# A change to a kernel

A Trainium2 kernel in raw Bass. Each change is traced through the code before it is run; then its result is given, and at the end why.

## The inputs

From the reference program:

~~~python
D_MODEL = 1024
BATCH = 1
SEQ = 512
DEPTH = 1
N_META = 16
EPS = 1e-6
DA_HEADS = 4
DA_HEAD_DIM = 64
DA_V_DIM = 2 * DA_HEAD_DIM
DA_WIDTH = DA_HEADS * DA_V_DIM
ROPE_THETA = 500000.0
ROPE_DIM = DA_HEAD_DIM // 4
Q_BLOCK = 128
GLA_HEADS = 4
GLA_DK = 64
GLA_DV = 128
GLA_WIDTH = GLA_HEADS * GLA_DV
GLA_GATE_RANK = 16
GLA_TAU = 16.0
GLA_CHUNK = 64
MIX_WIDTH = DA_WIDTH + GLA_WIDTH
IN_SIZES = (DA_HEADS * 2 * DA_HEAD_DIM, DA_HEADS * 2 * DA_HEAD_DIM, DA_WIDTH, GLA_HEADS * GLA_DK, GLA_HEADS * GLA_DK, GLA_WIDTH, GLA_WIDTH, GLA_GATE_RANK, GLA_GATE_RANK)
IN_WIDTH = sum(IN_SIZES)
PEER_HEADS = 8
PEER_NKEYS = 128
PEER_EXPERTS = PEER_NKEYS * PEER_NKEYS
PEER_KEY_DIM = 128
PEER_TOPK = 16
PEER_BLOCK = 256
POOL_WINDOWS = (2, 4, 8, 16)
N_POOL_GROUPS = 4
D_POOL = D_MODEL // 2
POOL_GROUP = D_POOL // N_POOL_GROUPS
N_HEADS = 8
D_LAT = D_MODEL // 8
N_IDX_HEADS = 8
D_IDX = 32
INDEX_SCALE = (N_IDX_HEADS ** -0.5) * (D_IDX ** -0.5)
ATTN_SCALE = D_LAT ** -0.5
def setup_inputs(seed=0):
    out = dict(first_inputs(seed))
    for name, value in second_inputs(seed + 1).items():
        if name != "x":
            out[name + "_2"] = value
    return out
def setup_inputs(seed=0):
    import zlib
    import numpy as np
    out = dict(_drawn_inputs(seed))
    spreads = {}
    factors = {'gla_norm_w': 2.697, 'b_gate_2': 8.0, 'kv_norm_g_2': 3.579}
    for name, (base, spread) in spreads.items():
        noise = np.random.default_rng([zlib.crc32(name.encode()), seed]).standard_normal(out[name].shape)
        drawn = base * np.exp(spread * noise) if base else spread * noise
        out[name] = jnp.asarray(drawn.astype(out[name].dtype))
    for name, factor in factors.items():
        out[name] = (out[name] * factor).astype(out[name].dtype)
    return out
~~~

## The kernel

This version passes the check below. Parts that the changes do not touch are left out, as marked.

~~~python
import collections
import itertools
import math
from contextlib import ExitStack
import numpy as np
import concourse.bass as bass
from concourse import mybir
F32 = mybir.dt.float32
F32R = mybir.dt.float32r
BF16 = mybir.dt.bfloat16
U32 = mybir.dt.uint32
ALU = mybir.AluOpType
ACT = mybir.ActivationFunctionType
AX = mybir.AxisListType
P = 128
# ... lines 16 to 18 left out
NT = T // P
META = 16
TM = META + T
# ... lines 22 to 29 left out
DA_HEADS, DA_DIM, DA_V = 4, 64, 128
# ... lines 31 to 36 left out
CONSTS = {}
def _const_layout():
    at = 0
    for name, width in (("ident", P), ("causal", P), ("causal_fill", P), ("iota", P), ("sum_f", P + 2),
# ... lines 41 to 47 left out
def const_table():
# ... lines 49 to 57 left out
    put("ident", np.eye(P, dtype=np.float32))
# ... lines 59 to 79 left out
class Chain:
# ... lines 81 to 90 left out
    def end_loop(self, turns):
        assert self.n - self.start == self.per_turn, (self.n - self.start, self.per_turn)
        self.n = self.start + self.per_turn * turns
        self.turn = None
SEMAPHORES = []
class Scope:
# ... lines 97 to 100 left out
    def sem(self, name):
        sem = self.nc.alloc_semaphore(f"{self.name}_{name}")
# ... lines 103 to 106 left out
class WeightRing:
# ... lines 108 to 127 left out
    def round_hi(self, act, n, slot, turn, width=BANK, rows=SLAB):
        act.wait_ge(self.landed[slot], (turn + 1) * 16)
        act.wait_ge(self.slot_free, n + 1)
        act.activation(self.hi[:, slot, :rows, :width], self.raw[:, slot, :rows, :width], ACT.Copy)\
# ... lines 132 to 148 left out
class Gemm:
    def __init__(self, s, ring, bank, name="", banks=NBANK):
        self.ring, self.bank, self.banks = ring, bank, banks
        self.tile_done, self.bank_free = s.sem(name + "tile_done"), s.sem(name + "bank_free")
        self.slab0, self.tile0 = ring.next, 0
    def plan(self, blocks, turns=1):
# ... lines 155 to 164 left out
        if turns > 1:
# ... lines 166 to 169 left out
        self.slab0 += turns * per[0]
        self.tile0 += turns * per[1]
# ... lines 172 to 225 left out
    def take(self, eng, b, use, turn=0):
# ... lines 227 to 256 left out
    def on_vector(self, dve, chain, use, front=None):
# ... lines 258 to 272 left out
class NormColumns:
    def __init__(self, s, rows, meta, gain_col, hi, lo, ident, bank, xs=None, junk=None,
# ... lines 275 to 278 left out
        self.meta, self.gain, self.hi, self.lo, self.ident, self.bank = meta, gain_col, hi, lo, ident, bank
# ... lines 280 to 288 left out
    def on_scalar(self, act, ready, between=None, after_1=None):
# ... lines 290 to 294 left out
        for k in range(KD):
            act.wait_ge(self.turned, k + 1)
            act.activation(self.hi[:, k, self.cols], self.bank[:, (k + self.turn) % NBANK, :], ACT.Copy,
# ... lines 298 to 330 left out
    def on_tensor(self, pe):
        def turn_token(t, k):
            last = pe.transpose(self.bank[:, (k + self.turn) % NBANK, t * P:(t + 1) * P],
                                self.xs[:, t, k * P:(k + 1) * P], self.ident)
            if t == NT - 1:
                last.then_inc(self.turned, 1)
        def turn_meta(b):
            for k in range(KD):
                last = pe.transpose(self.bank[:, b, k * META:(k + 1) * META],
                                    self.xs[0:META, NT, k * P:(k + 1) * P], self.ident[0:META, 0:META])
# ... lines 341 to 356 left out
def phase_project_1(nc, bank, const, io, life):
    with ExitStack() as ctx:
# ... lines 359 to 379 left out
        S = {n: s.sem(n) for n in names}
        lam_in, lam_prod, lam_sum, lam = (L[n] for n in ("lam_in", "lam_prod", "lam_sum", "lam"))
        ident = const[:, CONSTS["ident"][0]:CONSTS["ident"][1]]
        with ExitStack() as first:
            f = Scope(nc, first, "pn")
            h, junk = f.sb("h", [P, NT + 1, D]), f.sb("junk", [P, D])
            norm = NormColumns(f, h[:, 0:NT, :], h[0:META, NT, :], gain, xh, xl, ident, bank, xs=h, junk=junk,
# ... lines 387 to 455 left out
        def _(act):
# ... lines 457 to 475 left out
            for g in range(4):
                act.wait_ge(S["b_done"], g + 1)
                at_end = CHUNK - 1 if g < 2 else 0
                act.activation(ends[:, g, :], bank[:, SIDE + 1 + g % 2, :]
                               .rearrange("p (c i) -> p c i", i=CHUNK)[:, :, at_end], ACT.Copy)
# ... lines 481 to 491 left out
            for g in range(4):
                act.wait_ge(S["k_turned"], g + 1)
                act.activation(ksT[g].rearrange("p t c -> p (t c)"), bank[:, SIDE + 1 + g % 2, :], ACT.Copy)\
                    .then_inc(S["k_taken"], 1)
            act.wait_ge(S["k_turned"], 5)
            act.activation(kmT[:, :], bank[0:META, SIDE + 1, 0:GK], ACT.Copy).then_inc(S["k_taken"], 1)
            act.wait_ge(S["decayed"], 1)
            for i in range(4):
                round_to(v_b["slab0"] + i + 2)
                if i == 0:
                    act.wait_ge(S["kv_done"], 1)
                    for m in range(2):
                        last = act.activation(st[:, m, 0, :], bank[:, SIDE, m * GLA_DV:(m + 1) * GLA_DV], ACT.Copy,
                                              scale=decay_m[:, m:m + 1])
                    last.then_inc(S["kv_taken"], 1)
                for n in (2 * i, 2 * i + 1):
                    d, cp, half = chunk_units[n]
                    act.wait_ge(S["kv_done"], n + 2)
                    for j in range(2):
                        for m in range(2):
# ... lines 512 to 515 left out
                            last = act.activation(st[:, g, to, :],
                                                  bank[:, SIDE + (n + 1) % 3, (j * 2 + m) * GLA_DV:(j * 2 + m + 1) * GLA_DV],
                                                  ACT.Copy, scale=decay[:, g, ch:ch + 1])
# ... lines 519 to 525 left out
        def _(pe):
# ... lines 527 to 563 left out
            for g in range(4):
# ... lines 565 to 567 left out
                for t in range(NT):
                    last = pe.transpose(bank[:, SIDE + 1 + g % 2, t * P:(t + 1) * P], ks[:, g, t * P:(t + 1) * P], ident)
# ... lines 570 to 572 left out
            for m in range(2):
                last = pe.transpose(bank[0:META, SIDE + 1, m * P:(m + 1) * P], km[:, m, :], ident)
# ... lines 575 to 750 left out
            dve.sem_inc(S["states"], 1)
            def take_output(u):
                t, hp = u // 2, u % 2
                dve.wait_ge(S["o_done"], u + 1)
                out = L["mix_g"][:, t, :].rearrange("p (m hp v) -> p m hp v", m=2, hp=2)[:, :, hp, :]
                dve.tensor_copy(out, bank[:, SIDE + u % 3, 0:2 * GLA_DV].rearrange("p (m v) -> p m v", m=2))\
                    .then_inc(S["o_taken"], 1)
            for u in range(4):
                take_output(u)
            take(gr_b)
            dve.wait_ge(S["lam_landed"], 16 * 4)
            dve.wait_ge(S["norm_w_landed"], 16)
            for n in range(2):
                chain(dve.tensor_tensor(lam_prod[:, n, :], lam_in[:, 2 * n, :], lam_in[:, 2 * n + 1, :], ALU.mult))
            dve.tensor_reduce(lam_sum[:, :], lam_prod[:, :, :], AX.X, ALU.add).then_inc(S["lam_done"], 1)
            for u in range(4, 8):
                take_output(u)
            dve.wait_ge(S["lam_exp"], 1)
            chain(dve.tensor_tensor(lam[:, 0:1], lam[:, 1:2], lam[:, 0:1], ALU.subtract))
            chain(dve.tensor_scalar(lam[:, 0:1], lam[:, 0:1], -LAM_INIT, None, ALU.add))
def first_slab(i):
    return (i + KD // 2 // SLAB) % (KD // SLAB)
def phase_diff_attention(nc, bank, const, io, life):
    with ExitStack() as ctx:
        s = Scope(nc, ctx, "da")
        q, k, km, v, vm, mix, mix_g, gr = (life[n] for n in ("q", "k", "k_m", "v", "v_m", "mix", "mix_g", "gr"))
        qT = s.sb("qT", [P, DA_HEADS, T])
        kT = s.sb("kT", [P, DA_HEADS, TM])
        norm_w, sq, lam = life["norm_w"], s.sb("sq", [P, NT * GLA_HEADS, GLA_DV]), life["lam"]
        ss, root = s.sb("ss", [P, NT * GLA_HEADS]), s.sb("root", [P, NT * GLA_HEADS])
        p = s.sb("p", [P, 2, 2, TM])
        a = s.sb("a", [P, 2, TM])
        aT = s.sb("aT", [P, 2, T])
        aTm = s.sb("aTm", [META, 2, P])
        nmax, total, inv = s.sb("nmax", [P, 4]), s.sb("total", [P, 4]), s.sb("inv", [P, 4])
        q_ready, k_ready = s.sem("q_ready"), s.sem("k_ready")
        squared, mean, rooted = s.sem("squared"), s.sem("mean"), s.sem("rooted")
        q_turned, k_turned = s.sem("q_turned"), s.sem("k_turned")
        scored, maxed, exped, pair_done = s.sem("scored"), s.sem("maxed"), s.sem("exped"), s.sem("pair_done")
        diffed, a_turned, aT_ready = s.sem("diffed"), s.sem("a_turned"), s.sem("aT_ready")
        o_done, o_taken = s.sem("o_done"), s.sem("o_taken")
        vec, own_squared = s.sem("vector_steps"), s.sem("own_squared")
        ident = const[:, CONSTS["ident"][0]:CONSTS["ident"][1]]
        turns = [(hd, t) for hd in range(DA_HEADS) for t in range(NT)]
        def pair(r, c):
            return 2 * c
        def scores_of(r, c):
            return bank[:, pair(r, c):pair(r, c) + 2, :].rearrange("p b n -> p (b n)")[:, 0:TM]
        O_BANK, M_BANK, W_BANK = 4, 5, 6
        LINEAR_FROM = 4
        block = s.block()
        ring, out_ss = life["ring"], life["out_ss"]
        @block.sync
        def _(sp):
            for n in range(SLOTS):
                ring.load(sp, n, n, weight_slab(io["w_out"], first_slab(n), 0))
        @block.gpsimd
        def _(pool):
            ring.open_raw(pool)
            for n in range(SLOTS - 1):
                ring.take_lo(pool, n, n)
        @block.scalar
        def _(act):
            for hd in range(DA_HEADS):
                act.wait_ge(q_turned, hd + 1)
                act.activation(qT[:, hd, :], bank[:, hd, :], ACT.Copy, scale=DA_DIM ** -0.5).then_inc(q_ready, 1)
            act.activation(sq[:, :, :].rearrange("p (t h) v -> p t h v", t=NT),
                           mix_g[:, :, :].rearrange("p t (h v) -> p t h v", h=GLA_HEADS), ACT.Square)\
                .then_inc(squared, 1)
            for r in range(len(turns) + 5):
                if r >= 5:
                    hd, t = turns[r - 5]
                    act.wait_ge(o_taken, r - 4)
                    act.activation(sq[:, 0, :], mix[:, t, hd * DA_V:(hd + 1) * DA_V], ACT.Square,
                                   accum_out=out_ss[:, t * DA_HEADS + hd:t * DA_HEADS + hd + 1]).then_inc(own_squared, 1)
                    act.wait_ge(own_squared, r - 4)
                if 6 <= r < 6 + SLOTS - 1:
                    ring.round_hi(act, r - 6, r - 6, 0)
                if 3 <= r < len(turns) + 3:
                    e = r - 3
# ... lines 831 to 837 stand in the diff
                    act.activation(root[:, :], ss[:, :], ACT.Sqrt).then_inc(rooted, 1)
                if r < len(turns):
                    for c in range(2):
                        u = 2 * r + c
                        act.wait_ge(maxed, u + 1)
                        if r >= 2:
                            act.wait_ge(diffed, r - 1)
                        act.activation(p[:, r % 2, c, :], scores_of(r, c), ACT.Exp,
                                       bias=nmax[:, u % 4:u % 4 + 1], accum_out=total[:, u % 4:u % 4 + 1])\
                            .then_inc(exped, 1)
        @block.tensor
        def _(pe):
            def columns(b, hd, src, turned):
                for t in range(NT):
                    last = pe.transpose(bank[:, b, t * P:(t + 1) * P], src[:, t, hd * P:(hd + 1) * P], ident)
                last.then_inc(turned, 1)
            ring.open_slots(pe)
            for hd in range(DA_HEADS):
                columns(hd, hd, q, q_turned)
                columns(DA_HEADS + hd, hd, k, k_turned)
            pe.wait_ge(q_ready, 1)
            for hd in range(DA_HEADS):
                last = pe.transpose(bank[:, 0, hd * META:(hd + 1) * META], km[:, hd * P:(hd + 1) * P],
                                    ident[0:META, 0:META])
            last.then_inc(k_turned, 1)
            pe.wait_ge(q_ready, DA_HEADS)
            pe.wait_ge(k_ready, DA_HEADS + 1)
            def score(r, c):
                hd, t = turns[r]
                u = 2 * r + c
                if r:
                    pe.wait_ge(exped, u - 1)
                cc = slice(c * DA_DIM, (c + 1) * DA_DIM)
                b = pair(r, c)
                pe.matmul(bank[:, b, :], qT[cc, hd, t * P:(t + 1) * P], kT[cc, hd, 0:BANK],
                          start=True, stop=True)
                pe.matmul(bank[:, b + 1, 0:TM - BANK], qT[cc, hd, t * P:(t + 1) * P],
# ... lines 875 to 882 stand in the diff
                last.then_inc(a_turned, 1)
            def weigh_values(e):
                hd = turns[e][0]
                pe.wait_ge(aT_ready, e + 1)
                if e:
                    pe.wait_ge(o_taken, e)
                o = bank[:, O_BANK, 0:DA_V]
                pe.matmul(o, aTm[:, e % 2, :], vm[:, hd * DA_V:(hd + 1) * DA_V], start=True, stop=False)
                for kt in range(NT):
                    last = pe.matmul(o, aT[:, e % 2, kt * P:(kt + 1) * P],
                                     v[:, kt, hd * DA_V:(hd + 1) * DA_V], start=False, stop=kt == NT - 1)
                last.then_inc(o_done, 1)
# ... lines 895 to 906 stand in the diff
            for hd in range(DA_HEADS):
                dve.wait_ge(k_turned, hd + 1)
                dve.tensor_copy(kT[:, hd, META:TM], bank[:, DA_HEADS + hd, :]).then_inc(k_ready, 1)
            dve.wait_ge(k_turned, DA_HEADS + 1)
            dve.tensor_copy(kT[:, :, 0:META],
                            bank[:, 0, 0:DA_HEADS * META].rearrange("p (h m) -> p h m", m=META))\
                .then_inc(k_ready, 1)
            def norm_sums():
                dve.wait_ge(squared, 1)
                chain(dve.tensor_reduce(ss[:, :], sq[:, :, :], AX.X, ALU.add))
                dve.tensor_scalar(ss[:, :], ss[:, :], 1.0 / GLA_DV, EPS, ALU.mult, ALU.add).then_inc(mean, 1)
            def weigh_linear(r):
                n, t = r, r // GLA_HEADS
                o = mix_g[:, t, r % GLA_HEADS * GLA_DV:(r % GLA_HEADS + 1) * GLA_DV]
                last = dve.scalar_tensor_tensor(o, o, root[:, n:n + 1], norm_w[:, :], ALU.mult, ALU.mult)
                if r % GLA_HEADS == GLA_HEADS - 1:
                    chain(last)
                    dve.tensor_tensor(mix_g[:, t, :], mix_g[:, t, :], gr[:, t, :], ALU.mult)
            def take_output(e):
                hd, t = turns[e]
                dve.wait_ge(o_done, e + 1)
                dve.tensor_copy(mix[:, t, hd * DA_V:(hd + 1) * DA_V], bank[:, O_BANK, 0:DA_V])\
                    .then_inc(o_taken, 1)
            def maximum(r, c):
                u = 2 * r + c
                dve.wait_ge(scored, u + 1)
                if u >= 4:
                    dve.wait_ge(exped, u - 3)
                dve.tensor_reduce(nmax[:, u % 4:u % 4 + 1], scores_of(r, c), AX.X, ALU.max, negate=True)\
                    .then_inc(maxed, 1)
            for r in range(len(turns) + 4):
                if r >= 4:
                    take_output(r - 4)
                if r < len(turns):
                    maximum(r, 0)
                if 1 <= r <= len(turns):
                    e = r - 1
                    o = 2 * (e % 2)
                    dve.wait_ge(exped, 2 * e + 2)
                    if e >= 2:
                        dve.wait_ge(a_turned, e - 1)
                    chain(dve.reciprocal(inv[:, o:o + 2], total[:, o:o + 2]))
                    dve.tensor_scalar(a[:, e % 2, :], p[:, e % 2, 0, :], inv[:, o:o + 1], None, ALU.mult)
                    chain(dve.tensor_tensor(inv[:, o + 1:o + 2], inv[:, o + 1:o + 2], lam[:, 0:1], ALU.mult))
                    dve.scalar_tensor_tensor(a[:, e % 2, :], p[:, e % 2, 1, :], inv[:, o + 1:o + 2],
                                             a[:, e % 2, :], ALU.mult, ALU.add).then_inc(diffed, 1)
                if r < len(turns):
                    maximum(r, 1)
                if r == 0:
                    norm_sums()
                if r == LINEAR_FROM:
                    dve.wait_ge(rooted, 1)
                    chain(dve.reciprocal(root[:, :], root[:, :]))
                if LINEAR_FROM <= r:
                    weigh_linear(r - LINEAR_FROM)
class TurnColumns:
    def __init__(self, s, source, hi, lo, ident, bank, name="t_"):
        self.source, self.hi, self.lo, self.ident, self.bank = source, hi, lo, ident, bank
        self.turned, self.hi_done, self.done = s.sem(name + "turned"), s.sem(name + "hi"), s.sem(name + "done")
    def on_tensor(self, pe, ks):
        for k in ks:
            for t in range(NT):
                last = pe.transpose(self.bank[:, 4 + k % 4, t * P:(t + 1) * P], self.source(k, t), self.ident)
            last.then_inc(self.turned, 1)
    def on_scalar(self, act, ks):
        for k in ks:
            act.wait_ge(self.turned, k + 1)
            act.activation(self.hi[:, k, :], self.bank[:, 4 + k % 4, :], ACT.Copy).then_inc(self.hi_done, 1)
    def on_vector(self, dve, ks):
        for k in ks:
            dve.wait_ge(self.hi_done, k + 1)
            dve.tensor_tensor(self.lo[:, k, :], self.bank[:, 4 + k % 4, :], self.hi[:, k, :].bitcast(F32), ALU.subtract)\
                .then_inc(self.done, 1)
PEER_H, PEER_KEYS, PEER_K = 8, 128, 16
HP = 2 * PEER_H
def phase_mix_out(nc, bank, const, io, life):
    dead = list(SEMAPHORES)
    SEMAPHORES.clear()
    SEMAPHORES.extend(life["ring_sems"])
    with ExitStack() as ctx:
# ... lines 987 to 998 left out
        ident = const[:, CONSTS["ident"][0]:CONSTS["ident"][1]]
# ... lines 1000 to 1004 left out
        turn = TurnColumns(s, source, xh, xl, ident, bank)
# ... lines 1006 to 1087 left out
def place(nc, name, at, shape, dt=F32):
    with ExitStack() as over:
        if at:
            over.enter_context(nc.sbuf_tensor(f"below_{name}", [P, at], F32))
        return over.enter_context(nc.sbuf_tensor(name, shape, dt))
Programs = collections.namedtuple("Programs", "sync gpsimd scalar tensor vector ahead")
def phase_peer(nc, bank, const, io, life):
    with ExitStack() as ctx:
        s = Scope(nc, ctx, "pe")
        h = life["h"]
        K, B = PEER_K, HP // 4
# ... lines 1099 to 1109 left out
        ident = const[:, CONSTS["ident"][0]:CONSTS["ident"][1]]
# ... lines 1111 to 1123 left out
        with ExitStack() as first:
# ... lines 1125 to 1139 left out
            norm = NormColumns(f, h, None, gain, xh, xl, ident, bank, gain_landed=gain_landed, turn=A_BANK)
# ... lines 1141 to 1153 left out
        S = {n: s.sem(n) for n in names}
# ... lines 1155 to 1295 left out
        def on_scalar(act, ahead):
            def split_hi(i):
# ... lines 1298 to 1300 left out
                act.activation(wh[:, i % RING, :], raw[:, i % RAW, :], ACT.Copy).then_inc(S["w_hi"], 1)
            def take_item(i):
                kind, n = stream[i]
                act.wait_ge(S["item_done"], i + 1)
                if kind == "query":
                    if n >= 2:
                        act.wait_ge(S["scored"], n - 1)
                    act.activation(qT[:, n % 2, :], bank[:, A_BANK + i % 2, :], ACT.Copy).then_inc(S["taken"], 1)
# ... lines 1309 to 1312 left out
            def take_scores(n):
# ... lines 1314 to 1317 left out
                act.activation(sc[:, b % 2, :, :].rearrange("p (t i) k -> p t i k", i=4)[:, :, i, :],
                               bank[:, S_BANK + n % 2, :].rearrange("p (t k) -> p t k", t=NT), ACT.Copy)\
# ... lines 1320 to 1323 left out
            def take_spread(g):
# ... lines 1325 to 1328 left out
                act.activation(slices[:, piece % 2, :, n:n + SPREAD].rearrange("p i n -> p n i"),
                               bank[:, G_BANK + g % 4, :].rearrange("p (n i) -> p n i", n=SPREAD), ACT.Copy)\
                    .then_inc(S["spread_taken"], 1)
            def split_hidden(n):
# ... lines 1333 to 1337 left out
                act.activation(hh[:, n % 4, :], a_in[:, n % 4, :], ACT.Copy).then_inc(S["h_hi"], 1)
# ... lines 1339 to 1355 left out
        def on_tensor(pe):
# ... lines 1357 to 1378 left out
            def turn_picks():
                pe.wait_ge(S["picked"], B)
                pe.wait_ge(S["hot_used"], B)
                for j in range(3):
                    last = pe.transpose(bank[:, G_BANK + j, 0:P], pick[:, NT - 1, j, :], ident)
# ... lines 1384 to 1418 left out
        def on_vector(dve, ahead, own, weigh):
# ... lines 1420 to 1451 left out
            def number_lanes():
                dve.tensor_tensor(cell_f[:, 0, :], ident, iota, ALU.mult)
# ... lines 1454 to 1621 left out
        self.banks, self.before = {}, {}
# ... lines 1623 to 1651 left out
def phase_second(nc, bank, io, life):
    with ExitStack() as ctx:
# ... lines 1654 to 1660 left out
        B = 2 * X
# ... lines 1662 to 1674 left out
        score = over("score", B + 18688, [P, NT, TM])
# ... lines 1676 to 1717 left out
        S = {n: s.sem(n) for n in names}
        w_landed = [s.sem(f"w_landed{k}") for k in range(RAW)]
        taken_by = {"act": S["act_taken"], "dve": S["dve_taken"]}
        ident = const[:, CONSTS["ident"][0]:CONSTS["ident"][1]]
# ... lines 1722 to 1727 left out
        norm_2 = NormColumns(Scope(nc, ctx, "s2b"), h, None, gain_2, fh, fl, ident, bank, xs_2, junk_2,
# ... lines 1729 to 1737 left out
        I_BANK, C_BANK, M_BANK = 4, 6, 7
        SC_BANK, T_BANK, O_BANK, PM_BANK = 4, 6, 7, 3
# ... lines 1740 to 1847 left out
        def split_hi(act, i):
# ... lines 1849 to 1851 left out
            act.activation(wh[:, i % RING, 0:width(i)], raw[:, i % RAW, 0:width(i)], ACT.Copy)\
# ... lines 1853 to 1856 left out
        def on_scalar(act):
            def take(i):
# ... lines 1859 to 1871 left out
                elif kind == "weigh":
                    act.activation(wiT[:, :], got[0:IDX_H, :], ACT.Copy).then_inc(S["act_taken"], 1)
                else:
# ... lines 1875 to 1879 left out
                    if len(banks) == 2:
                        act.activation(dst[:, 0:HM], got[:, 0:HM], ACT.Copy)
                        act.activation(dst[:, HM:TM], bank[:, banks[1], 0:HM], ACT.Copy).then_inc(S["act_taken"], 1)
                    else:
                        act.activation(dst, got, ACT.Copy).then_inc(S["act_taken"], 1)
# ... lines 1885 to 1892 left out
            def attend(n):
                if n >= 4:
# ... lines 1895 to 1897 left out
                    act.activation(oh[:, hd, t * P:(t + 1) * P], bank[:, O_BANK, 0:P], ACT.Copy)\
                        .then_inc(S["o_hi"], 1)
                if 3 <= n <= NP + 2:
# ... lines 1901 to 1905 left out
                    act.activation(pTm[:, e % 2, :], bank[0:META, PM_BANK, 0:P], ACT.Copy)
                    act.activation(pT[:, e % 2, 0:(t + 1) * P], bank[:, T_BANK, 0:(t + 1) * P], ACT.Copy)\
# ... lines 1908 to 1943 left out
            for k in range(2):
                for t in range(2):
                    act.activation(xs[:, t, halves[k]], xg[:, t, halves[k]], ACT.Copy, scale=rstd[:, 1, t:t + 1])\
                        .then_inc(S["scaled_a"], 1)
            for k in range(KD):
                act.wait_ge(S["x_turned"], k + 1)
                act.activation(xh[:, k, tokens], bank[:, k, :], ACT.Copy, scale=gain[:, k:k + 1]).then_inc(S["x_hi"], 1)
            act.wait_ge(S["small_landed"], 16 * 5)
            for i in range(N):
# ... lines 1953 to 1967 left out
                if i == at["q", 4]:
                    act.wait_ge(S["c_back"], 1)
                    act.activation(cT[:, META:TM], bank[:, C_BANK, :], ACT.Copy)
                    act.activation(cT[:, 0:META], bank[:, M_BANK, 0:META], ACT.Copy).then_inc(S["c_ready"], 1)
                if i == MIX_AT:
                    act.wait_ge(S["summed"], len(units))
                    for g in range(POOL_GROUPS):
                        act.wait_ge(S["mixed"], g + 1)
                        act.activation(ph[:, g, :], bank[:, 4 + g, :], ACT.Copy, scale=scale[:, g:g + 1])\
                            .then_inc(S["mixed_hi"], 1)
                if i == at["yb", 0]:
                    act.wait_ge(S["conv_done"], 1)
                    act.wait_ge(S["o_lo"], NP)
                    act.activation(vh[:, :, :], conv, ACT.Copy).then_inc(S["conv_hi"], 1)
                if kind == "yc":
                    for d in (2 * n, 2 * n + 1):
                        act.wait_ge(S["summed_c"], d + 1)
                        act.activation(mh[:, d, :], m_sum[:, d, :], ACT.Copy).then_inc(S["m_hi"], 1)
# ... lines 1986 to 1988 left out
                if kind == "up":
                    act.wait_ge(S["hidden"], n + 1)
                    act.activation(ah[:, n, :], hid[:, n % 2, :], ACT.Copy).then_inc(S["a_hi"], 1)
            last_stats.on_scalar(act, lambda e, t: e.wait_ge(S["h_done"], NT + t + 1))
        def on_tensor(pe):
# ... lines 1994 to 2078 left out
            def attend(n):
# ... lines 2080 to 2096 left out
                if 2 <= n <= NP + 1:
# ... lines 2098 to 2102 left out
                    pe.transpose(bank[0:META, PM_BANK, 0:P], p[:, e % 3, 0:META], ident)
                    for kt in range(t + 1):
                        last = pe.transpose(bank[:, T_BANK, kt * P:(kt + 1) * P],
                                            p[:, e % 3, META + kt * P:META + (kt + 1) * P], ident)
# ... lines 2107 to 2119 left out
            def turn_half(e):
                pe.wait_ge(S["scaled_a"], 2 * (e + 1))
                pe.wait_ge(S["scaled_v"], 2 * (e + 1))
                for k in range(e * PART, (e + 1) * PART):
                    for t in range(NT):
                        last = pe.transpose(bank[:, k, t * P:(t + 1) * P], xs[:, t, k * P:(k + 1) * P], ident)
                    last.then_inc(S["x_turned"], 1)
            turn_half(0)
            for i in range(N):
# ... lines 2129 to 2141 left out
                if i == 0:
                    pe.wait_ge(S["scaled_m"], 1)
                    for k in range(KD):
                        last = pe.transpose(bank[:, I_BANK, k * META:(k + 1) * META],
                                            xs[0:META, NT, k * P:(k + 1) * P], ident[0:META, 0:META])
                    last.then_inc(S["x_turned"], 1)
                if i == at["q", 0]:
                    pe.wait_ge(S["act_taken"], plan.count[at["weigh", 0]])
                    for t in range(NT):
                        pe.transpose(bank[:, C_BANK, t * P:(t + 1) * P], craw[:, META + t * P:META + (t + 1) * P],
                                     ident)
                    pe.transpose(bank[0:META, M_BANK, 0:P], craw[:, 0:META], ident)
                    for t in range(NT):
                        last = pe.transpose(bank[:, M_BANK, P + t * IDX_H:P + (t + 1) * IDX_H],
                                            wiT[:, t * P:(t + 1) * P], ident[0:IDX_H, 0:IDX_H])
                    last.then_inc(S["c_turned"], 1)
                if i == at["q", 3]:
                    pe.wait_ge(S["c_done"], NT + 1)
                    for t in range(NT):
                        pe.transpose(bank[:, C_BANK, t * P:(t + 1) * P], c[:, t, :], ident)
                    pe.transpose(bank[:, M_BANK, 0:META], cm[:, :], ident[0:META, 0:META]).then_inc(S["c_back"], 1)
# ... lines 2163 to 2186 left out
        def on_vector(dve):
            chain = Chain(dve, S["vector_steps"])
            def index_sum(n):
                t, hd = units[n]
                dve.wait_ge(S["relued"], n + 1)
                got, acc = rel[:, n % 2, 0:seen(t)], score[:, t, 0:seen(t)]
# ... lines 2193 to 2198 left out
            def own_scores():
                dve.wait_ge(S["summed"], len(units))
                for t in range(NT):
                    own = score[:, t, META + t * P:seen(t)]
                    last = dve.tensor_tensor(own, own, causal, ALU.mult)
                chain(last)
                for t in range(NT):
                    own = score[:, t, META + t * P:seen(t)]
                    last = dve.tensor_tensor(own, own, causal_fill, ALU.add)
                chain(last)
            def strike_8():
                for t in range(NT):
                    last = dve.max(best[:, t, :], score[:, t, 0:seen(t)])
                chain(last)
                for t in range(NT):
                    work = score[:, t, 0:seen(t)]
                    last = dve.match_replace(work, best[:, t, :], work, NEG)
                chain(last)
            def make_bias():
                for t in range(NT):
                    last = dve.tensor_scalar(bias[:, t, 0:seen(t)], score[:, t, 0:seen(t)], 2 * NEG / 3, 1.0,
# ... lines 2220 to 2334 left out
            for i in range(N):
# ... lines 2336 to 2346 left out
                if i == at["q", 1]:
                    dve.wait_ge(S["c_turned"], 1)
                    dve.tensor_scalar(wi[:, :, :],
                                      bank[:, M_BANK, P:P + NT * IDX_H].rearrange("p (t h) -> p t h", t=NT),
                                      INDEX_SCALE, None, ALU.mult).then_inc(S["wi_ready"], 1)
                    dve.tensor_copy(cm[:, :], bank[0:META, M_BANK, 0:P])
# ... lines 2353 to 2405 left out
        bank = whole.enter_context(nc.psum_tensor("bank", [P, NBANK, BANK], F32))
# ... lines 2407 to 2520 left out
~~~

## The check

Each version is built for the chip and then run in the instruction-level simulator with its race detector on. The run must end, and the outputs must be finite and agree with the reference within bounds. A version can fail by a data race, a semaphore race, a deadlock, NaN or inf, wrong values, a read of memory that it has not written, or a refusal by the build. The simulator fills memory that was never written with NaN and refuses most reads of bytes that still belong to an earlier tile.

## Change 1, to the kernel above

~~~diff
--- before.py
+++ after.py
@@ -831,7 +831,7 @@
                     act.wait_ge(a_turned, e + 1)
                     if e >= 2:
                         act.wait_ge(o_done, e - 1)
-                    act.activation(aTm[:, e % 2, :], bank[0:META, M_BANK, 0:P], ACT.Copy)
+                    act.activation(aTm[:, e % 2, :], bank[0:META, M_BANK, e % 2 * P:(e % 2 + 1) * P], ACT.Copy)
                     act.activation(aT[:, e % 2, :], bank[:, W_BANK + e % 2, :], ACT.Copy).then_inc(aT_ready, 1)
                 if r == 1:
                     act.wait_ge(mean, 1)
@@ -875,8 +875,9 @@
                           kT[cc, hd, BANK:TM], start=True, stop=True).then_inc(scored, 1)
             def turn_weights(e):
                 pe.wait_ge(diffed, e + 1)
-                pe.wait_ge(aT_ready, e)
-                pe.transpose(bank[0:META, M_BANK, 0:P], a[:, e % 2, 0:META], ident)
+                if e >= 2:
+                    pe.wait_ge(aT_ready, e - 1)
+                pe.transpose(bank[0:META, M_BANK, e % 2 * P:(e % 2 + 1) * P], a[:, e % 2, 0:META], ident)
                 for kt in range(NT):
                     last = pe.transpose(bank[:, W_BANK + e % 2, kt * P:(kt + 1) * P],
                                         a[:, e % 2, META + kt * P:META + (kt + 1) * P], ident)
@@ -895,12 +896,12 @@
             for r in range(len(turns) + 3):
                 if r < len(turns):
                     score(r, 0)
+                if 2 <= r <= len(turns) + 1:
+                    turn_weights(r - 2)
+                if r < len(turns):
+                    score(r, 1)
                 if r >= 3:
                     weigh_values(r - 3)
-                if r < len(turns):
-                    score(r, 1)
-                if 2 <= r <= len(turns) + 1:
-                    turn_weights(r - 2)
         @block.vector
         def _(dve):
             chain = Chain(dve, vec)
~~~

### Trace

1. Hunks in order.
 - ACT: the `aTm` copy now reads `bank[0:META, M_BANK, e % 2 * P:(e % 2 + 1) * P]`, that is columns 0:128 or 128:256 of bank 5.
 - PE `turn_weights`: `pe.wait_ge(aT_ready, e)` becomes `aT_ready >= e - 1` for e >= 2, and the transpose writes the matching half of bank 5.
 - PE loop: the order per trip becomes score(r,0), turn_weights(r-2), score(r,1), weigh_values(r-3).

2. Columns and legality. One bank is 512 fp32 (2 KiB); columns 0:256 fit. Writer and reader use the same `e % 2`, so each copy reads the half that its own transpose wrote. The output has 16 partitions and 128 columns as before. Nothing in bank 5 accumulates, so flag clearing by a transpose does no harm to the other half's data. Values are right if timing is.

3. Do banks 6 and 7 keep their protection? turn_weights(4) writes bank 6, last read by the copy of e=2. `aT_ready >= 3` means that copies 0, 1 and 2 have completed. For e = 0 and 1 the banks are 6 and 7. Their earlier use was for k columns 2 and 3, read by DVE into `kT`; `pe.wait_ge(k_ready, DA_HEADS + 1)` covers those reads. Bank 5 held k column 1 and is covered by the same wait. `aT` and `aTm` slots: copy e waits `o_done >= e - 1`, so weigh_values(e-2) is finished. Those are closed.

4. Does the new PE order block? Trip r=5: score(5,0) wants exped 9, exps 0..8, issued by ACT trips 0..4. turn_weights(3) wants diffed 4, made in DVE trip 4, which needs exped 8, and take_output(0), which needs o_done 1 from PE trip 3. It also wants aT_ready 2, copies 0 and 1, from ACT trips 3 and 4. score(5,1) wants exped 10 from ACT trip 4, whose maximum(4,1) follows diffed 4 on DVE. weigh_values(2) wants aT_ready 3: ACT trip 5 first squares output 0 (o_taken 1), then copies e=2 on a_turned 3 and o_done 1. Everything comes from earlier work.
 First trips: r=2 runs turn_weights(0) without an aT_ready wait. Last trips: r=17 runs turn_weights(15) with aT_ready 14, then weigh_values(14); r=18 runs weigh_values(15), wanting aT_ready 16 from ACT trip 18. No cycle appears.

5. Is a score bank overwritten too soon? score(r,c) still waits exped u-1, which covers exp u-2 on the same pair of banks, and that exp follows its maximum. Moving turn_weights between the scores leaves this intact.

6. Bank 5 itself: can PE write one half while ACT reads the other? Take e=1 on PE, trip 3. The waits ahead of it are exped 5 (exps 0..4), diffed 2 (which needs exped 4), and no aT_ready at all, since e < 2. The copy of e=0 runs in ACT trip 3, after exp u=5, on `a_turned >= 1`. a_turned 1 was posted in PE trip 2. Nothing that PE waited for follows this copy: exped 5 comes from u=4, ahead of it on ACT, and diffed 2 needs only exps 0..3. So the transpose for e=1 into bank 5 columns 128:256 and ACT's read of bank 5 columns 0:128 are unordered.

7. Does another wait close it in a middle trip? For e=6, PE trip 8: aT_ready 5 covers copies 0..4. weigh_values(4) in trip 7 also waits for aT_ready 5. exped 15 ends with u=14, before ACT's trip 8, where the copy of e=5 lies. The DVE chain to diffed 7 needs exped 14 and a_turned 5, neither past that copy. The copy of e=5 therefore stays unordered with the transpose for e=6. The last pair, e=14 copied and e=15 transposed with aT_ready 14, is the same. The removed `aT_ready >= e` was the only ordering of this pair.

8. Do disjoint columns excuse it? Both accesses cover partitions 0:16, the first quadrant. The Trainium skill's PSUM page says that a TensorE write and a ScalarE read in one bank and quadrant at once raise a collision even at disjoint columns, and tells kernels to guard by bank and quadrant, not by address. Splitting bank 5 into halves therefore separates bytes but not the protected unit.

9. Weighing: slots, values, semaphore counts and progress close. The fault left is the bank 5 overlap between PE's transpose e and ACT's copy e-1, first for e=1 and recurring at each later pair. The forecast is a data race in the form of a PSUM bank conflict. The remaining doubt is whether the detector judges by bank or by bytes.

Verdict before the run: it fails with a data race (chance of passing: 13 in 100).

### Result

The version failed with a data race.

~~~text
PsumBankConflict: PSUM bank conflict (core 0): Activation READ(bank) and the earlier PE WRITE(bank) both use PSUM bank 5, partitions 0-31, and nothing orders them: the earlier instruction is PE instruction #1121 and engine Activation is only synchronized with PE instructions through #1118.
Prior Instruction I-2290 :  PE Matmult wait:S[da_diffed]>=2 out=[dt.float32@bank_set+2688:[[4096, 16], [1, 128]]] in=[dt.float32@b1c_const_set:[[2452, 128], [1, 128]], dt.float32@da_a_set+528:[[1056, 128], [1, 16]]] start_tensor_calc=True stop_tensor_calc=True is_transpose=True tile_size=(128, 32) tile_position=(0, 0) 
Current Instruction I-2026 : ACT Activation wait:S[da_a_turned]>=1 out=[dt.float32@da_aTm_set:[[256, 16], [1, 128]]] in=[dt.float32@bank_set+2560:[[4096, 16], [1, 128]], 0, 1, 0] func=ActivationFunctionType.Copy 
~~~

## Trying a fix

Step 6 found this fault. PE #1121 is the bank 5 transpose for e=1, released by `diffed` 2; the Activation read, waiting only for `a_turned` 1, is the `aTm` copy of e=0. Offsets 2688 and 2560 are the two halves, and both lie in partitions 0-31.

~~~diff
--- before.py
+++ after.py
@@ -878,8 +878,9 @@
                 if e >= 2:
                     pe.wait_ge(aT_ready, e - 1)
-                pe.transpose(bank[0:META, M_BANK, e % 2 * P:(e % 2 + 1) * P], a[:, e % 2, 0:META], ident)
                 for kt in range(NT):
-                    last = pe.transpose(bank[:, W_BANK + e % 2, kt * P:(kt + 1) * P],
-                                        a[:, e % 2, META + kt * P:META + (kt + 1) * P], ident)
+                    pe.transpose(bank[:, W_BANK + e % 2, kt * P:(kt + 1) * P],
+                                 a[:, e % 2, META + kt * P:META + (kt + 1) * P], ident)
+                pe.wait_ge(aT_ready, e)
+                last = pe.transpose(bank[0:META, M_BANK, e % 2 * P:(e % 2 + 1) * P], a[:, e % 2, 0:META], ident)
                 last.then_inc(a_turned, 1)
             def weigh_values(e):
~~~

The four transposes into banks 6 and 7 keep the relaxed wait; only the bank 5 write waits for copy e-1. `a_turned` moves to that last transpose, so it still covers all five. The new risk is deadlock: in PE trip r, copy r-3 needs `a_turned` r-2 from trip r-1, and `o_done` r-4 and `o_taken` r-4, resting on trip r-2. No cycle results, counts are unchanged, and a hidden second fault looks unlikely. Chance of passing: 93 in 100.

The patched version passed the check.

The run confirms the guard, the moved `a_turned` increment and the new order in the simulator; the patched version was not run on a chip. The patch cures the fault. It gives up overlap of the bank 5 write with copy e-1, which leaves the two column halves without use. `score(r, 1)`, queued behind the bank 5 transpose, again waits for that copy. The transposes into banks 6 and 7 keep the looser wait.

## Why change 1 failed

The rule is in the Trainium skill's PSUM page: what must be guarded is the bank and its 32-partition quadrant, not the address. Before the change two waits did so: `aT_ready >= e` in `turn_weights`, and the one in `weigh_values(r - 3)` ahead of it. That page has such a collision mostly spoiling the read. A chip would be harmed whenever the two accesses overlap in time (not run).

The trace in hindsight. The forecast was right. Step 6 decided it, and step 8 supplied the rule.

Step 7 is false in "The removed `aT_ready >= e` was the only ordering of this pair." In the kernel before the change `weigh_values(r - 3)` also stood ahead of `turn_weights(r - 2)`, and its wait, `aT_ready` r-2, equals e: 1 for e=1 and 15 for e=15. The move of that call removed a second guard.

The result settles the doubt in step 9: the detector judges by bank and quadrant, not bytes. The patched version has the guard back for the bank 5 transpose alone, and passed.

To carry over. When a PSUM buffer is doubled inside one bank and a wait is loosened to match, check that PE's next write is still ordered after the other engine's read of that bank and quadrant. Count also the waits lost when a call that carried one moves later.
